# A change to a kernel

A Trainium2 kernel in raw Bass. Each change is traced through the code before it is run; then its result is given, and at the end why.

## The inputs

From the reference program:

~~~python
D_MODEL = 1024
BATCH = 1
SEQ = 256
DEPTH = 1
DEC_BATCH = 1
DEC_SEQ = 256
PAST_LEN = 128
N_MOD = 6
D_SGU = D_MODEL
CHUNK = 128
SGU_HEADS = D_SGU // 128
SGU_HEAD_DIM = D_SGU // SGU_HEADS
D_POOL = D_MODEL
POOL_WINDOWS = (2, 4, 8, 16)
POOL_GROUPS = len(POOL_WINDOWS)
POOL_GROUP_DIM = D_POOL // POOL_GROUPS
N_BRANCH = 2
D_IN = 2 * D_SGU + D_POOL + N_BRANCH * D_MODEL
N_GROUPS = 4
EXPERTS_PER_GROUP = 8
N_EXPERTS = N_GROUPS * EXPERTS_PER_GROUP
TOP_K = 2
D_EXPERT = D_MODEL // 2
EXPERT_BLOCK = 128
ALPHA = (2.0 * DEPTH) ** 0.25
BETA = (8.0 * DEPTH) ** -0.25
LN_EPS = 1e-5
kernel_name = "hybrid_sgu_pool_hmoe_encoder"
_drawn_inputs = setup_inputs
def setup_inputs(seed: int = 0) -> dict:
    key = jax.random.key(seed)
    ks = jax.random.split(key, 32)
    def nrm(k, shape, scale):
        return jax.random.normal(k, shape, jnp.float32) * scale
    L, D = DEPTH, D_MODEL
    return {
        "x_prompt": nrm(ks[0], (BATCH, SEQ, D), 1.0),
        "x_sample": nrm(ks[1], (DEC_BATCH, DEC_SEQ, D), 1.0),
        "c_prompt": nrm(ks[2], (BATCH, D), 1.0),
        "c_sample": nrm(ks[3], (DEC_BATCH, D), 1.0),
        "w_mod": nrm(ks[4], (L, D, N_MOD * D), 0.5 * D ** -0.5),
        "b_mod": nrm(ks[5], (L, N_MOD * D), 0.01),
        "w_in": nrm(ks[6], (L, D, D_IN), D ** -0.5),
        "b_in": nrm(ks[7], (L, D_IN), 0.01),
        "w_spatial": nrm(ks[8], (L, SGU_HEADS, CHUNK, CHUNK), CHUNK ** -0.5),
        "b_spatial": 1.0 + nrm(ks[9], (L, SGU_HEADS, CHUNK), 0.1),
        "sgu_g": 1.0 + nrm(ks[10], (L, D_SGU), 0.05),
        "sgu_b": nrm(ks[11], (L, D_SGU), 0.01),
        "w_pool": nrm(ks[12], (L, POOL_GROUPS, POOL_GROUP_DIM, POOL_GROUP_DIM), POOL_GROUP_DIM ** -0.5),
        "pool_scale": 1.0 + nrm(ks[13], (L, D_POOL), 0.05),
        "w_branch_a": nrm(ks[14], (L, D_SGU, D), D_SGU ** -0.5),
        "w_branch_b": nrm(ks[15], (L, D_POOL, D), D_POOL ** -0.5),
        "w_out": nrm(ks[16], (L, D, D), BETA * D ** -0.5),
        "ln1_g": 1.0 + nrm(ks[17], (L, D), 0.05),
        "ln1_b": nrm(ks[18], (L, D), 0.01),
        "w_router_group": nrm(ks[19], (L, D, N_GROUPS), D ** -0.5),
        "b_router_group": nrm(ks[20], (L, N_GROUPS), 0.01),
        "w_router_expert": nrm(ks[21], (L, D, N_EXPERTS), D ** -0.5),
        "b_router_expert": nrm(ks[22], (L, N_EXPERTS), 0.01),
        "w_exp_gate": nrm(ks[23], (L, N_EXPERTS, D, D_EXPERT), D ** -0.5),
        "w_exp_up": nrm(ks[24], (L, N_EXPERTS, D, D_EXPERT), D ** -0.5),
        "w_exp_down": nrm(ks[25], (L, N_EXPERTS, D_EXPERT, D), BETA * D_EXPERT ** -0.5),
        "ln2_g": 1.0 + nrm(ks[26], (L, D), 0.05),
        "ln2_b": nrm(ks[27], (L, D), 0.01),
    }
def setup_inputs(seed=0):
    import zlib
    import numpy as np
    out = dict(_drawn_inputs(seed))
    spreads = {}
    factors = {'b_mod': 8.0,
     'b_in': 8.0,
     'b_spatial': 8.0,
     'sgu_g': 22.994,
     'sgu_b': 64.0,
     'pool_scale': 8.0,
     'ln1_b': 5.219,
     'b_router_group': 57.491,
     'b_router_expert': 51.264,
     'ln2_b': 6.241}
    for name, (base, spread) in spreads.items():
        noise = np.random.default_rng([zlib.crc32(name.encode()), seed]).standard_normal(out[name].shape)
        drawn = base * np.exp(spread * noise) if base else spread * noise
        out[name] = __import__('jax').numpy.asarray(drawn.astype(out[name].dtype))
    for name, factor in factors.items():
        out[name] = (out[name] * factor).astype(out[name].dtype)
    return out
~~~

## The kernel

This version passes the check below. Parts that the changes do not touch are left out, as marked.

~~~python
import concourse.bass as bass
from concourse import mybir
from contextlib import ExitStack
from functools import partial
D = 1024
REQ = 2
SEQ = 256
TOK = REQ * SEQ
KC = D // 128
TILES = TOK // 128
HALF = 64
D_IN = 5 * D
NEXP = 32
NGRP = 4
EPG = NEXP // NGRP
DE = D // 2
FC = DE // 128
CAP = 64
# ... lines 19 to 23 left out
ALPHA = 2.0 ** 0.25
# ... lines 25 to 32 left out
def hybrid_encoder(nc, x_prompt, x_sample, c_prompt, c_sample, w_mod, b_mod, w_in, b_in, w_spatial,
# ... lines 34 to 42 left out
    with ctx:
        base = (nc.sbuf_base + 63) // 64 * 64
        def at(name, shape, dt, off):
            return nc.alloc_sbuf_tensor_at(name, shape, dt, offset=base + off)
        def sem(name):
            return ctx.enter_context(nc.semaphore(name))
        K = 1024
        SLOT = 48 * K
        R0 = 3 * SLOT
        S0 = R0 + 16 * K
        gate_w = [at(f"gate_w{s}", [128, KC, DE], f32, s * SLOT) for s in range(3)]
        up_w = [at(f"up_w{s}", [128, KC, DE], f32, s * SLOT + 16 * K) for s in range(3)]
        down_w = [at(f"down_w{d}", [128, FC, D], f32, d * SLOT + 32 * K) for d in range(2)]
        h2_hi = [at(f"h2_hi{i}", [128, KC, 128], f32r, 2 * SLOT + (32 + 4 * i) * K) for i in range(TILES)]
# ... lines 57 to 93 left out
        res = at("res", [128, TILES, D], f32, R0)
# ... lines 95 to 107 left out
        tab = at("tab", [1, 2, NEXP + 1], i32, S0 + 2528)
        slots = at("slots", [128, CAP], f32, S0 + 2816)
        next_slots = at("next_slots", [128, CAP], f32, S0 + 2048)
        T0 = S0 + 9728
# ... lines 112 to 131 left out
        h2 = [at(f"h2_{i}", [128, KC, 128], f32, T0 + o) for i, o in enumerate((12288, 16384, 20480, 8192))]
        h2_lo = [at(f"h2_lo{i}", [128, KC, 128], f32r, T0 + o) for i, o in enumerate((12288, 16384, 20480, 8192))]
# ... lines 134 to 145 left out
        prod = at("prod", [128, 2, TILES, NEXP], f32, T0 + 4480)
        rounds = at("rounds", [128, 5, NEXP], f32, T0 + 1536)
        before_m = at("before_m", [128, 4, 128], bf16, T0 + 512)
        request_m = at("request_m", [128, 2, 128], bf16, T0 + 5504)
        slot_tmp = at("slot_tmp", [128, 2, CAP], f32, T0 + 3456)
        assert Q0 + 3936 + base <= nc.sbuf_usable_end
# ... lines 152 to 163 stand in the diff
        x_t_x = at("x_t_x", [128, 2, 4, CAP], f32, T0)
        yout_x = at("yout_x", [128, 512], f32, T0 + 4096)
        B = [ctx.enter_context(nc.psum_tensor(f"bank{i}", [128, 512], f32)) for i in range(8)]
# ... lines 167 to 202 left out
        pe_rt = sem("pe_rt")
# ... lines 204 to 220 left out
        pe_out = sem("pe_out")
        dve_mean = sem("dve_mean")
        dve_h2t = sem("dve_h2t")
        act_rt = sem("act_rt")
        act_res = sem("act_res")
# ... lines 226 to 246 left out
        dve_m = sem("dve_m")
        dve_mlo = sem("dve_mlo")
# ... lines 249 to 255 stand in the diff
        act_sel = sem("act_sel")
        pool_pad = sem("pool_pad")
        pool_c = sem("pool_c")
        pool_win = sem("pool_win")
        e_gu = [sem(f"e_gu{s}") for s in range(3)]
        e_half = sem("e_half")
# ... lines 262 to 264 left out
        m_sem = {n: sem("e_" + n) for n in ("sl", "xs", "xr", "xtr", "xt", "gum", "silu", "hid", "htr", "ht", "ym", "yo")}
        x_sem = {n: sem("x_" + n) for n in ("sl", "xs", "xr", "xtr", "xt", "gum", "silu", "hid", "htr", "ht", "ym", "yo")}
        dve_selx = sem("dve_selx")
        f_g = [sem(f"f_g{i}") for i in range(TILES)]
        gum_half = sem("gum_half")
        sp_go = sem("sp_go")
# ... lines 271 to 299 left out
            def sync(self):
                self.e.wait_ge(self.s, self.n)
# ... lines 302 to 304 left out
        def unit_source(u):
            seg, half = u // 2, u % 2
# ... lines 307 to 309 left out
            else:
                src = win_cols(seg, half)
# ... lines 312 to 315 left out
        def gate_src(w, e):
            return w[0, bass.ds(e, 1), :, :].rearrange("a (p k) n -> p (a k) n", p=128)
        def columns_of(e, kc):
# ... lines 319 to 324 stand in the diff
        def _(sp):
            def load_unit(u):
                if u >= 2:
                    sp.wait_ge(dve_wlo, 4 * (u - 1))
                sp.dma_start(raw[:, u % 2, :, :], unit_source(u)).then_inc(s_w[u % 2], 16)
            def load_mod(m):
                sp.wait_ge(pe_mod, m - 1)
                sp.dma_start(modraw[:, m % 2, :, :], mod_source(m)).then_inc(s_m[m % 2], 16)
            for r, x in enumerate((x_prompt, x_sample)):
                sp.dma_start(xin[:, 2 * r:2 * r + 2, :], x[0, :, :].rearrange("(i p) d -> p i d", p=128)).then_inc(s_x[r], 16)
            for m in range(KC):
                if m == 6:
                    sp.dma_start(raw[:, 0, :, 0:256], unit_source(0)[:, :, 0:256]).then_inc(s_wfirst, 16)
                sp.dma_start(modraw0[m][:, :, :], mod_source(m)).then_inc(s_m0[m], 16)
            sp.dma_start(raw[:, 0, :, 256:512], unit_source(0)[:, :, 256:512]).then_inc(s_w[0], 16)
# ... lines 340 to 363 left out
            sp.wait_ge(pe_rt, 2 * TILES)
            load_down(1, 1)
            def next_gate_up(e, s):
                done = sp.value_load(tab[0:1, 1, bass.ds(e - 2, 1)], min_val=0, max_val=16)
                sp.wait_ge(m_sem["gum"], e - 2)
                sp.sem_inc(sp_go, 1)
                sp.wait_ge(x_sem["gum"], done + 1)
                sp.sem_inc(sp_go, 1)
                load_gate_up(e, s)
            def next_down(e, d):
                done = sp.value_load(tab[0:1, 1, bass.ds(e - 1, 1)], min_val=0, max_val=16)
                sp.wait_ge(m_sem["ym"], e - 1)
                sp.sem_inc(sp_go, 1)
                sp.wait_ge(x_sem["ym"], done + 1)
# ... lines 378 to 396 stand in the diff
                next_gate_up(e, e % 3)
                next_down(e, e % 2)
            for i, written, count in ((0, pool_f, 1), (2, f_o, 2), (1, pool_f, 2)):
                sp.wait_ge(written, count)
                for r, y in enumerate((y_prompt, y_sample)):
                    sp.dma_start(y[0, HALF * i:HALF * i + HALF, :], y_second[i][HALF * r:HALF * r + HALF, :]).then_inc(s_out, 16)
            sp.wait_ge(f_o, 4)
            last = TILES - 1
            sp.dma_start(y_prompt[0, HALF * last:HALF * last + HALF, :], y_second[last][0:HALF, :]).then_inc(s_out, 16)
            sp.wait_ge(s_out, 32 * TILES)
        @block.gpsimd
        def _(pool):
# ... lines 409 to 417 left out
            for kc in H_POOL:
                for r in range(REQ):
                    half = slice(SEQ * r, SEQ * r + SEQ)
# ... lines 421 to 487 left out
            for r in range(REQ):
                pool.dma_start(scale2_bc[HALF * r:HALF * r + HALF, :],
# ... lines 490 to 495 stand in the diff
                pool.dma_start(round_y[bass.ds(row, rows), 0:512], y[0:rows, :]).then_inc(done, 16)
                pool.dma_start(round_y[bass.ds(row, rows), 512:1024], y[64:64 + rows, :]).then_inc(done, 16)
            def turns_of(e):
                more = pool.value_load(tab[0:1, 0, bass.ds(e, 1)], min_val=0, max_val=7)
                first = pool.value_load(tab[0:1, 1, bass.ds(e, 1)], min_val=0, max_val=FURTHER)
                return more, first
            def further_rounds(e, more, first):
                def store_further(r):
                    turn = pool.snap(e + 1 + first + r)
                    pool.wait_ge(x_sem["yo"], first + r + 2)
                    pool.sem_inc(pool_go, 1)
# ... lines 507 to 515 left out
                pool.wait_ge(m_sem["yo"], e + 1)
# ... lines 517 to 540 left out
        def _(pe):
            def mm(out, lhsT, rhs, start=True, stop=True):
                return pe.matmul(out, lhsT, rhs, start=start, stop=stop, skip_group_check=True)
# ... lines 544 to 559 left out
            for i in range(TILES):
# ... lines 561 to 563 left out
                for kc in range(KC):
                    bank = B[2 * (i % 2) + kc // 4]
# ... lines 566 to 625 left out
            def pooled(g):
# ... lines 627 to 634 left out
                for o in range(2):
                    cols = slice(128 * o, 128 * o + 128)
# ... lines 637 to 687 left out
            def out_half(i, c):
                bank = B[2 * (i % 2) + c]
# ... lines 690 to 759 left out
            def count(first, last, lhsT, src, start=False, stop=False):
# ... lines 761 to 763 left out
            count(0, 4, nothing, 0, start=True)
            count(0, 3, before, 1)
            for back in range(1, TILES):
                count(back, 3, behind, 1)
                count(0, 3 - back, ahead, 1 + back)
            for i in range(TILES):
                x = count(4, 4, every, 1 + i, stop=(i == TILES - 1))
            x.then_inc(pe_lg, 1)
# ... lines 772 to 786 stand in the diff
                return x
            def x_transposes(rows, bank, chunks=range(4)):
# ... lines 789 to 801 stand in the diff
                pe.sem_inc(pe_go, 1)
                view = hd[CAP:128, :].rearrange("c (p f) -> c f p", f=FC)
                for fc in range(FC):
                    x = pe.transpose(bank[:, CAP * fc:CAP * fc + CAP], view[:, fc, :], ident[CAP:128, CAP:128])
                x.then_inc(sm["htr"], 1)
            def down(ht, d, bank, chunks):
                for fc in chunks:
# ... lines 809 to 826 stand in the diff
                        x = mm(B[2][:, 256 * (kc % 2):256 * (kc % 2) + 256], piece[i][:, kc, :], sel_group[:, i, :, :].rearrange("p a s -> p (a s)"),
# ... lines 828 to 842 stand in the diff
                pe.wait_ge(e_dn[d], 16 * (e // 2 + 1))
                if e == 0:
                    pe.wait_ge(act_rt, 2 * TILES + 1)
                else:
# ... lines 847 to 890 stand in the diff
                    pair_begun(n)
                if e == NEXP - 2:
                    pe.wait_ge(act_res, 1)
# ... lines 894 to 896 left out
                main_transposes(e)
# ... lines 898 to 903 left out
            def other_turns_ended(e):
                ahead = pe.value_load(tab[0:1, 1, e:e + 1], min_val=0, max_val=FURTHER)
                pe.wait_ge(x_sem["yo"], ahead + 1)
                pe.sem_inc(pe_go, 1)
            def expert(e):
# ... lines 909 to 912 left out
                main_gate_up(e)
                joined_again(pe, f"pe_{e}")
            def turns_of(e):
                more = pe.value_load(tab[0:1, 0, bass.ds(e, 1)], min_val=0, max_val=7)
# ... lines 917 to 923 stand in the diff
                selected(sel_x, B[7], 1).then_inc(x_sem["xs"], 1)
            def further_columns(turns):
                pe.wait_ge(x_sem["xr"], turns + 1)
                x_transposes(x_rows_x, B[6]).then_inc(x_sem["xtr"], 1)
            def further_column(kc):
                return x_t_x[:, kc // 4, kc % 4, :]
            def further_gate_up(e, turns):
                pe.wait_ge(x_sem["xt"], turns + 1)
                gate_up(further_column, e % 3, B[4], x_sem)
            def further_transposes(turns):
                pe.wait_ge(x_sem["hid"], turns + 1)
                h_transposes(sg_hid, B[7], x_sem)
            def further_down(e, turns):
                pe.wait_ge(x_sem["ht"], turns + 1)
                down(hid_t_x, e % 2, B[5], range(FC)).then_inc(x_sem["ym"], 1)
            def further_round(e, turns):
                further_selected(turns, x_sem["sl"], turns + 1)
# ... lines 941 to 944 left out
            def with_further(e):
# ... lines 946 to 955 left out
                if e > 2:
                    main_down(e - 1)
                for n in pairs[1:]:
                    pair_begun(n)
# ... lines 960 to 966 stand in the diff
                pe.wait_ge(e_dn[e % 2], 16 * (e // 2 + 1))
                further_down(e, first)
# ... lines 969 to 971 left out
                if e == NEXP - 1:
                    pe.wait_ge(act_res, 1)
# ... lines 974 to 977 left out
            def residual(i, c):
                mm(sums[i][c][:, :], ident, res[:, i, 512 * c:512 * c + 512], start=True, stop=False)
            def last_rows(i):
                for c in range(2):
                    rows = slice(CAP * c, CAP * c + CAP)
                    x = mm(sums[i][c][:, :], last_t[rows, i, :], yout[1][rows, :], start=False, stop=True)
# ... lines 984 to 999 stand in the diff
            residual(0, 0)
            residual(0, 1)
            main_transposes(NEXP - 1)
            main_down(NEXP - 1)
            pe.wait_ge(act_sel, 1)
            pe.wait_ge(m_sem["yo"], NEXP)
# ... lines 1006 to 1024 left out
        def _(act):
            def copy(out, in_, scale=1.0):
                return act.activation(out, in_, ACT.Copy, scale=scale)
# ... lines 1028 to 1052 left out
            for kc in H_ORDER:
                if kc == H_ORDER[0]:
                    act.wait_ge(dve_aff, 1)
                    for r in range(REQ):
                        x = act.activation(h_hi[:, kc, SEQ * r:SEQ * r + SEQ], n_t[:, kc, SEQ * r:SEQ * r + SEQ], ACT.Identity,
                                           scale=scale1p[:, kc, r:r + 1], bias=mod_t[:, 0, kc, r:r + 1])
# ... lines 1059 to 1088 left out
            def pool_evac(g):
                for o in range(2):
# ... lines 1091 to 1093 left out
                    act.activation(g32[o][:, :], MX[o][:, :], ACT.Copy,
                                   scale=pcol[:, 40 + 2 * g + o:41 + 2 * g + o]).then_inc(act_pt, 1)
# ... lines 1096 to 1186 left out
            def chunk_order(i):
                act.wait_ge(dve_h2, i + 1)
                copy(h2[i][:, :, :], z_row[i % 2][:, :].rearrange("t (p k) -> t k p", k=KC)).then_inc(act_h2, 1)
# ... lines 1190 to 1200 left out
                h2_columns(2, hb, (B[2], B[3]))
            deviation2(3)
# ... lines 1203 to 1208 stand in the diff
            act.wait_ge(dve_st, 3)
# ... lines 1210 to 1227 stand in the diff
            def hid_columns(sm, bank, ht, n):
# ... lines 1229 to 1235 stand in the diff
            act.sem_inc(x_sem["yo"], 1)
            def turns_of(e):
                more = act.value_load(tab[0:1, 0, bass.ds(e, 1)], min_val=0, max_val=7)
                first = act.value_load(tab[0:1, 1, bass.ds(e, 1)], min_val=0, max_val=FURTHER)
                return more, first
            def further_rows(turns):
                act.wait_ge(x_sem["xs"], turns + 1)
                copy(x_rows_x[0:CAP, :], B[6][0:CAP, :])
                copy(x_rows_x[CAP:128, :], B[7][CAP:128, :]).then_inc(x_sem["xr"], 1)
            def further_round(turns):
                further_rows(turns)
# ... lines 1247 to 1253 stand in the diff
                    act.wait_ge(pe_sel, 1)
                    copy(last_t[:, :, :].rearrange("p i n -> p (i n)"), B[2][:, :]).then_inc(act_sel, 1)
            def columns_ended(e):
                hid_columns(m_sem, B[3], hid_t, e)
                for n in pairs_selected(e):
                    pair_columns(n)
            def with_further(e):
# ... lines 1261 to 1264 left out
                gate_silu(x_sem, B[4], sg_hid, first, 1)
                hid_columns(x_sem, B[7], hid_t_x, first)
                with act.If(more > 1):
# ... lines 1268 to 1289 stand in the diff
                if e > 2:
# ... lines 1291 to 1298 stand in the diff
            act.activation(fin[:, 4, 0:1], eps_col[:, :], ACT.Sqrt).then_inc(act_sq, 1)
            def second_scaled(i):
                act.wait_ge(f_g[i], 32)
                copy(y_second[i][:, :], y_second[i][:, :], scale=route_w[:, 1, i:i + 1]).then_inc(f_s, 1)
# ... lines 1303 to 1307 left out
            def deviation(i):
# ... lines 1309 to 1311 left out
                act.activation(fin[:, 4, i:i + 1], fin[:, 3, i:i + 1], ACT.Sqrt, bias=eps_col[:, :], scale=1.0 / D).then_inc(act_sq, 1)
            sums = ((B[6], B[7]), (B[2], B[4]), (B[0], B[3]), (B[1], B[5]))
            def normed(i):
                act.wait_ge(f_nb, 1)
                for c in range(2):
                    act.activation(sums[i][c][:, :], y_first[i][:, 512 * c:512 * c + 512], ACT.Identity,
                                   scale=fin[:, 6, i:i + 1], bias=fin[:, 8, i:i + 1]).then_inc(f_u, 1)
# ... lines 1319 to 1329 left out
            last = TILES - 1
# ... lines 1331 to 1338 left out
        def _(dve):
# ... lines 1340 to 1390 left out
            def modulated(kc):
                for r in range(REQ):
                    half = slice(SEQ * r, SEQ * r + SEQ)
# ... lines 1394 to 1464 left out
            for n in range(8):
# ... lines 1466 to 1475 left out
                if n == 3:
                    dve.wait_ge(dve_row, 2)
                    for j in range(2):
                        rows = modrow[32 * j:32 * j + 2, 2, :]
# ... lines 1480 to 1645 left out
            dve.tensor_tensor(q1[:, 11, :], q1[:, 13, :], q1[:, 10, :], ALU.subtract).then_inc(dve_st, 1)
# ... lines 1647 to 1651 left out
            def slots_by_tile(w):
                return slots[:, :].rearrange("p (a n) -> p a n", a=1).broadcast_to([128, w, CAP])
            def chosen_pair(out, columns):
                return dve.tensor_tensor(out[:, :, :, :],
                                         slots[:, :].rearrange("p (i a s) -> p i a s", i=1, a=1).broadcast_to([128, TILES, 2, CAP]),
                                         columns.rearrange("p a (i s) -> p i a s", s=1).broadcast_to([128, TILES, 2, CAP]), ALU.is_equal)
            def chosen_rows(out, column):
                return dve.tensor_tensor(out, slots_by_tile(TILES),
# ... lines 1660 to 1667 stand in the diff
                link(dve.tensor_tensor(prod[:, :, :, :], onehot[:, :, :, :],
                                       place[:, :, :].rearrange("p (a i) n -> p a i n", a=1).broadcast_to([128, 2, TILES, NEXP]), ALU.mult))
# ... lines 1670 to 1672 left out
            dve.wait_ge(act_rt, 2 * TILES + 1)
            link(dve.tensor_reduce(q1[:, 14, :], q1[:, 2:6, :].rearrange("p g i -> p i g"), AX.X, ALU.add))
            dve.wait_ge(act_rt, 2 * TILES + 2)
# ... lines 1676 to 1701 left out
            def columns_in(xt, bank):
                return dve.tensor_copy(xt, bank[:, :].rearrange("p (k c s) -> p c k s", k=4, c=2))
# ... lines 1704 to 1727 left out
                dve.wait_ge(x_sem["yo"], turns + 1)
                dve.wait_ge(dve_gx, 6 * turns + 2)
                chosen_pair(sel_x, column.rearrange("p (a i) -> p a i", a=1).broadcast_to([128, 2, TILES])).then_inc(x_sem["sl"], 1)
            def further_columns(turns):
                dve.wait_ge(x_sem["xtr"], turns + 1)
                columns_in(x_t_x[:, :, :, :], B[6]).then_inc(x_sem["xt"], 1)
            def further_gate(e, turns):
                dve.tensor_scalar(side[:, 0, 3:4], n0[:, e:e + 1], -0.5, None, ALU.is_gt).then_inc(dve_gx, 1)
                dve.tensor_scalar(side[:, 1, 3:4], n0[:, e:e + 1], -0.5, None, ALU.is_le).then_inc(dve_gx, 1)
                dve.wait_ge(x_sem["yo"], turns + 1)
                dve.wait_ge(x_st, 32 * turns + 16)
                gate_of_slots(yout_x, dve_gx, 6 * turns + 4, side[:, 0, 3:4], side[:, 1, 3:4])
            def further_hidden(turns):
                dve.wait_ge(x_sem["silu"], turns + 1)
                dve.tensor_tensor(sg_hid[CAP:128, :], B[4][CAP:128, :], sg_hid[0:CAP, :], ALU.mult).then_inc(x_sem["hid"], 1)
            def further_out(turns):
                dve.wait_ge(x_sem["ym"], turns + 2)
                dve.tensor_tensor(yout_x[:, :], B[5][:, :], yout_x[:, :], ALU.mult).then_inc(x_sem["yo"], 1)
            def further_round(e, turns):
                further_chosen(e, turns)
                further_columns(turns)
                further_gate(e, turns)
# ... lines 1750 to 1756 stand in the diff
                                  ALU.is_equal).then_inc(m_sem["sl"], 1)
            def sides(e):
                w = min(3, NEXP - e)
                dve.tensor_scalar(side[:, 0, 0:w], n0[:, e:e + w], -0.5, None, ALU.is_gt).then_inc(dve_g, 1)
# ... lines 1761 to 1767 stand in the diff
                    dve.wait_ge(y_st[s], 16 * (e // 3))
                gate_of_slots(yout[s], dve_g, 2 * (e // 3 + 1) + 2 * e, side[:, 0, s:s + 1], side[:, 1, s:s + 1])
            def next_group(e):
                if e % 4 == 3 and e + 5 < NEXP:
                    chosen_group(e + 5)
            def out_rows(e):
                s = e % 3
                dve.wait_ge(m_sem["ym"], e + 1)
                dve.tensor_tensor(yout[s][:, :], B[1][:, :], yout[s][:, :], ALU.mult).then_inc(m_sem["yo"], 1)
# ... lines 1777 to 1782 left out
                dve.wait_ge(m_sem["yo"], e + 1)
# ... lines 1784 to 1793 left out
            def with_further(e):
# ... lines 1795 to 1799 left out
                dve.wait_ge(dve_selx, e)
                further_counted(e)
                dve.wait_ge(dve_gx, 6 * first + 2)
                dve.sem_inc(x_sem["sl"], 1)
                further_gate(e, first)
                further_hidden(first)
                further_out(first)
                with dve.If(more > 1):
# ... lines 1808 to 1842 stand in the diff
                parted(dve, f"dve_{e}", more)
                if e > 2:
# ... lines 1845 to 1852 stand in the diff
            sums = ((B[6], B[7]), (B[2], B[4]), (B[0], B[3]), (B[1], B[5]))
            def joined(i):
# ... lines 1855 to 1963 left out
~~~

## The check

Each version is built for the chip and then run in the instruction-level simulator with its race detector on. The run must end, and the outputs must be finite and agree with the reference within bounds. A version can fail by a data race, a semaphore race, a deadlock, NaN or inf, wrong values, a read of memory that it has not written, or a refusal by the build. The simulator fills memory that was never written with NaN and refuses most reads of bytes that still belong to an earlier tile.

## Change 1, to the kernel above

~~~diff
--- before.py
+++ after.py
@@ -152,12 +152,14 @@
         x_by_expert = at("x_by_expert", [128, 4, KC, CAP], f32, T0 + 24576)
         x_by_pair = at("x_by_pair", [128, 4, 4, 2, CAP], f32, T0 + 24576)
         x_rows = at("x_rows", [128, 512], f32, S0 + 5632)
+        x_rows_b = at("x_rows_b", [128, 512], f32, S0 + 3584)
         hid_t = at("hid_t", [128, FC, CAP], f32, S0 + 512)
         sel = at("sel", [128, TILES, 2, CAP], f32r, T0 + 32768)
         sel_group = at("sel_group", [128, TILES, 4, CAP], f32r, T0 + 32768)
         slot_of = at("slot_of", [128, NEXP, TILES], f32, S0 + 1536)
         hid_t_x = at("hid_t_x", [128, FC, CAP], f32, T0)
         sg_hid = at("sg_hid", [128, DE], f32, T0 + 36864)
+        sg_second = at("sg_second", [128, DE], f32, T0 + 34816)
         sel_x = at("sel_x", [128, TILES, 2, CAP], f32r, T0)
         yout = [at(f"yout{i}", [128, 512], f32, o) for i, o in enumerate((T0 + 2048, S0 + 3584, S0 + 5632))]
         x_rows_x = at("x_rows_x", [128, 512], f32, T0)
@@ -249,7 +251,8 @@
         dve_h2 = sem("dve_h2")
         act_h2 = sem("act_h2")
         act_h2hi = sem("act_h2hi")
-        dve_h2lo = sem("dve_h2lo")
+        pool_h2hi = sem("pool_h2hi")
+        pool_h2lo = sem("pool_h2lo")
         dve_rt = sem("dve_rt")
         dve_sel = sem("dve_sel")
         pe_sel = sem("pe_sel")
@@ -319,6 +322,10 @@
             if e // 4 % 2 == 0:
                 return x_by_expert[:, e % 4, kc, :]
             return x_by_pair[:, kc // 2, e % 4, kc % 2, :]
+        def gate_bank(e):
+            return B[2] if e == 1 else B[0]
+        def hid_of(e):
+            return sg_second if e == 1 else sg_hid
         def pairs_selected(e):
             return {2: (0, 1), 3: (2, 3)}.get(e, (e,) if 4 <= e < NEXP - 4 else ())
         @block.sync
@@ -378,19 +385,19 @@
                 sp.sem_inc(sp_go, 1)
                 load_down(e, d)
             sp.wait_ge(dve_rt, 2)
-            for e in range(3, NEXP - 2):
-                if e == 3:
-                    done = sp.value_load(tab[0:1, 1, 1:2], min_val=0, max_val=16)
-                    for first, freed, loaded in ((0, gum_half, e_half), (2, m_sem["gum"], e_gu[0])):
-                        sp.wait_ge(freed, 1)
-                        sp.sem_inc(sp_go, 1)
-                        sp.wait_ge(x_sem["gum"], done + 1)
-                        sp.sem_inc(sp_go, 1)
-                        for tile, w in ((gate_w[0], w_exp_gate), (up_w[0], w_exp_up)):
-                            for k in (first, first + 4):
-                                sp.dma_start(tile[:, k:k + 2, :], gate_src(w, 3)[:, k:k + 2, :]).then_inc(loaded, 16)
-                else:
-                    next_gate_up(e, e % 3)
+            done = sp.value_load(tab[0:1, 1, 1:2], min_val=0, max_val=16)
+            for half, freed, loaded in ((slice(0, KC // 2), gum_half, e_half), (slice(KC // 2, KC), m_sem["gum"], e_gu[0])):
+                sp.wait_ge(freed, 1)
+                sp.sem_inc(sp_go, 1)
+                sp.wait_ge(x_sem["gum"], done + 1)
+                sp.sem_inc(sp_go, 1)
+                for tile, w in ((gate_w[0], w_exp_gate), (up_w[0], w_exp_up)):
+                    sp.dma_start(tile[:, half, :], gate_src(w, 3)[:, half, :]).then_inc(loaded, 16)
+            next_gate_up(4, 1)
+            next_down(2, 0)
+            next_down(3, 1)
+            for e in range(5, NEXP - 2):
+                next_gate_up(e, e % 3)
                 next_down(e - 1, (e - 1) % 2)
             next_down(29, 1)
             for e in (30, 31):
@@ -490,6 +497,16 @@
                                mod_rows_d[1, r, :, :].rearrange("c n -> (c n)").partition_broadcast(HALF)).then_inc(s_mod2, 16)
                 pool.dma_start(shift2_bc[HALF * r:HALF * r + HALF, :],
                                mod_rows_d[2, r, :, :].rearrange("c n -> (c n)").partition_broadcast(HALF)).then_inc(s_mod2, 16)
+            pool.wait_ge(pe_out, 2 * TILES)
+            for i in range(TILES):
+                if i < 2:
+                    pool.wait_ge(act_h2, i + 1)
+                    pool.tensor_copy(h2_hi[i][:, :, :], h2[i][:, :, :]).then_inc(pool_h2hi, 1)
+                    pool.wait_ge(pool_h2hi, i + 1)
+                else:
+                    pool.wait_ge(act_h2hi, i - 1)
+                pool.wait_ge(pe_rt, 2 * i + 2)
+                pool.tensor_tensor(h2_lo[i][:, :, :], h2[i][:, :, :], h2_hi[i][:, :, :].bitcast(f32), ALU.subtract).then_inc(pool_h2lo, 1)
             pool.wait_ge(dve_rt, 2)
             def store(y, turn, done, rows):
                 row = turn * CAP
@@ -772,15 +789,8 @@
             for i in range(TILES):
                 x = mm(B[6][:, 256:256 + NEXP], first_half, both[:, 1 + i, :], start=(i == 0), stop=(i == TILES - 1))
             x.then_inc(pe_lg, 1)
-            def selected_alone(a, bank, chunks):
-                cols = slice(128 * chunks.start, 128 * chunks.stop)
-                for i in range(TILES):
-                    for c in range(2):
-                        piece = h2[i][:, 4 * c + chunks.start:4 * c + chunks.stop, :].rearrange("p k n -> p (k n)")
-                        x = mm(bank[CAP * c:CAP * c + CAP, cols], sel[:, i, a, :].bitcast(f32), piece, start=(i == 0), stop=(i == TILES - 1))
-                return x
-            def selected(chosen, bank, c):
-                for i in range(TILES):
+            def selected(chosen, bank, c, tiles=range(TILES)):
+                for i in tiles:
                     for piece in (h2_hi, h2_lo):
                         x = mm(bank[:, :], chosen[:, i, :, :].rearrange("p a s -> p (a s)"), piece[i][:, 4 * c:4 * c + 4, :].rearrange("p k n -> p (k n)"),
                                start=(i == 0 and piece is h2_hi), stop=(i == TILES - 1 and piece is h2_lo))
@@ -789,13 +799,15 @@
                 for k in chunks:
                     x = pe.transpose(bank[:, 128 * k:128 * k + 128], rows[:, 128 * k:128 * k + 128], ident)
                 return x
-            def gate_up(xt, s, bank, sm, halves=None, order=range(KC), half_done=None):
-                for n, kc in enumerate(order):
-                    if halves is not None and n == KC // 2:
+            def gate_up(xt, s, bank, sm, halves=None, half_done=None, ahead_of=None):
+                for kc in range(KC):
+                    if ahead_of is not None and kc == ahead_of[0]:
+                        ahead_of[1]()
+                    if halves is not None and kc == KC // 2:
                         pe.wait_ge(*halves)
-                    mm(bank[0:CAP, :], xt(kc), gate_w[s][:, kc, :], start=(n == 0), stop=(n == KC - 1))
-                    x = mm(bank[CAP:128, :], xt(kc), up_w[s][:, kc, :], start=(n == 0), stop=(n == KC - 1))
-                    if half_done is not None and n == KC // 2 - 1:
+                    mm(bank[0:CAP, :], xt(kc), gate_w[s][:, kc, :], start=(kc == 0), stop=(kc == KC - 1))
+                    x = mm(bank[CAP:128, :], xt(kc), up_w[s][:, kc, :], start=(kc == 0), stop=(kc == KC - 1))
+                    if half_done is not None and kc == KC // 2 - 1:
                         x.then_inc(half_done, 1)
                 x.then_inc(sm["gum"], 1)
             def h_transposes(hd, bank, sm):
@@ -809,18 +821,9 @@
                     mm(bank[0:CAP, :], ht[:, fc, :], down_w[d][:, fc, 0:512], start=(fc == 0), stop=(fc == FC - 1))
                     x = mm(bank[CAP:128, :], ht[:, fc, :], down_w[d][:, fc, 512:1024], start=(fc == 0), stop=(fc == FC - 1))
                 return x
-            def select_next(e):
-                if e == 0:
-                    pe.wait_ge(m_sem["sl"], 2)
-                    selected_alone(1, B[2], slice(0, 4)).then_inc(m_sem["xs"], 1)
-                elif e == 1:
-                    pe.wait_ge(dve_h2lo, TILES)
-                    pe.wait_ge(m_sem["sl"], 3)
-                    selected(sel, B[2], 0).then_inc(m_sem["xs"], 1)
-                    selected(sel, B[4], 1).then_inc(m_sem["xs"], 1)
-            def next_columns(e):
-                pe.wait_ge(m_sem["xr"], e + 3)
-                x_transposes(x_rows, B[2]).then_inc(m_sem["xtr"], 1)
+            def first_columns(half):
+                pe.wait_ge(m_sem["xr"], half + 1)
+                x_transposes((x_rows, x_rows_b)[half], B[4 + half]).then_inc(m_sem["xtr"], 1)
             def chunk_selected(kc, tiles):
                 for i in tiles:
                     for piece in (h2_hi, h2_lo):
@@ -828,15 +831,15 @@
                                start=(i == 0 and piece is h2_hi), stop=(i == TILES - 1 and piece is h2_lo))
                 return x
             def pair_begun(n):
-                pe.wait_ge(m_sem["sl"], 4 + n // 4)
-                pe.wait_ge(m_sem["xt"], 5 + n)
+                pe.wait_ge(m_sem["sl"], 3 + n // 4)
+                pe.wait_ge(m_sem["xt"], 4 + n)
                 chunk_selected(2 * (n % 4), range(TILES))
                 chunk_selected(2 * (n % 4) + 1, range(2))
             def pair_ended(n):
                 chunk_selected(2 * (n % 4) + 1, range(2, TILES)).then_inc(m_sem["xs"], 1)
             def main_transposes(e):
                 pe.wait_ge(m_sem["hid"], e + 1)
-                h_transposes(sg_hid, B[3], m_sem)
+                h_transposes(hid_of(e), B[3], m_sem)
             def main_down(e):
                 d = e % 2
                 pe.wait_ge(m_sem["ht"], e + 1)
@@ -847,44 +850,54 @@
                     pe.wait_ge(m_sem["yo"], e)
                 down(hid_t, d, B[1], range(FC // 2))
                 if e == 1:
-                    pe.wait_ge(m_sem["xr"], 5)
+                    pe.wait_ge(m_sem["xr"], 4)
                     x_transposes(x_rows, B[4]).then_inc(m_sem["xtr"], 1)
                 down(hid_t, d, B[1], range(FC // 2, FC)).then_inc(m_sem["ym"], 1)
             def gate_up_landed(e):
                 s = e % 3
                 if e == 3:
-                    pe.wait_ge(e_half, 64)
-                pe.wait_ge(e_gu[s], 32 * (e // 3 + 1) + (32 if s == 0 and e >= 3 else 0))
+                    pe.wait_ge(e_half, 32)
+                pe.wait_ge(e_gu[s], 32 * (e // 3 + 1))
             def main_gate_up(e):
                 s = e % 3
                 last = e == NEXP - 1
                 if last:
-                    pe.wait_ge(e_half, 96)
+                    pe.wait_ge(e_half, 64)
                 else:
                     gate_up_landed(e)
                 if e == 0:
                     pe.wait_ge(m_sem["xt"], 1)
-                    gate_up(partial(columns_of, e), s, B[0], m_sem, halves=(m_sem["xt"], 2), order=(0, 1, 4, 5, 2, 3, 6, 7), half_done=gum_half)
+                    gate_up(partial(columns_of, e), s, gate_bank(e), m_sem, halves=(m_sem["xt"], 2), half_done=gum_half, ahead_of=(2, partial(first_columns, 1)))
+                elif e == 1:
+                    pe.wait_ge(m_sem["xt"], 2)
+                    gate_up(partial(columns_of, e), s, gate_bank(e), m_sem, ahead_of=(KC // 2, partial(main_transposes, 0)))
                 else:
-                    pe.wait_ge(m_sem["xt"], 3 if e == 1 else 5 + 4 * (e // 4))
-                    gate_up(partial(columns_of, e), s, B[0], m_sem, halves=(e_gu[s], 32 * (e // 3 + 1)) if last else None)
+                    pe.wait_ge(m_sem["xt"], 4 + 4 * (e // 4))
+                    gate_up(partial(columns_of, e), s, gate_bank(e), m_sem, halves=(e_gu[s], 32 * (e // 3 + 1)) if last else None)
                 if last:
                     pe.wait_ge(dve_sel, 6)
                     for i in range(TILES):
                         x = pe.transpose(B[2][:, 128 * i:128 * i + 128], sel_last[:, i, :, :].rearrange("p a c -> p (a c)"), ident)
                     x.then_inc(pe_sel, 1)
-            def first_experts(e):
-                main_gate_up(e)
-                select_next(e)
-                main_transposes(e)
-                next_columns(e)
-                main_down(e)
-                if e == 0:
-                    pe.wait_ge(dve_rt, 2)
+            def turns_in_place(e):
                 more, first = turns_of(e)
                 with pe.If(more > 0):
                     with pe.Fori(0, more) as r:
                         further_round(e, pe.snap(first + r))
+            def first_experts():
+                main_gate_up(0)
+                main_gate_up(1)
+                main_down(0)
+                pe.wait_ge(dve_rt, 2)
+                turns_in_place(0)
+                pe.wait_ge(m_sem["sl"], 2)
+                selected(sel, B[4], 0).then_inc(m_sem["xs"], 1)
+                selected(sel, B[0], 1).then_inc(m_sem["xs"], 1)
+                main_transposes(1)
+                pe.wait_ge(m_sem["xr"], 3)
+                x_transposes(x_rows, B[2]).then_inc(m_sem["xtr"], 1)
+                main_down(1)
+                turns_in_place(1)
             def rest(e):
                 pairs = pairs_selected(e)
                 for n in pairs[0:1]:
@@ -917,7 +930,7 @@
                 first = pe.value_load(tab[0:1, 1, bass.ds(e, 1)], min_val=0, max_val=16)
                 return more, first
             def further_selected(turns, chosen, count):
-                pe.wait_ge(dve_h2lo, TILES)
+                pe.wait_ge(pool_h2lo, TILES)
                 pe.wait_ge(x_sem["yo"], turns + 1)
                 pe.wait_ge(chosen, count)
                 selected(sel_x, B[6], 0)
@@ -960,7 +973,7 @@
                     pair_ended(n)
                 gate_up_landed(e)
                 if e == NEXP - 1:
-                    pe.wait_ge(e_half, 96)
+                    pe.wait_ge(e_half, 64)
                 further_gate_up(e, first)
                 main_gate_up(e)
                 further_transposes(first)
@@ -984,16 +997,16 @@
                 x.then_inc(f_z, 1)
             pe.wait_ge(act_h2, TILES)
             mm(B[0][:, 0:256], ident, cst[:, 0:256])
+            pe.wait_ge(pool_h2lo, TILES)
             pe.wait_ge(m_sem["sl"], 1)
-            for h in range(2):
-                selected_alone(0, B[2 + h], slice(2 * h, 2 * h + 2)).then_inc(m_sem["xs"], 1)
-            for h in range(2):
-                pe.wait_ge(m_sem["xr"], h + 1)
-                x_transposes(x_rows, B[4 - 2 * h], range(2 * h, 2 * h + 2)).then_inc(m_sem["xtr"], 1)
+            selected(sel, B[2], 0).then_inc(m_sem["xs"], 1)
+            selected(sel, B[3], 1, range(2))
+            pe.wait_ge(act_rt, 2 * TILES + 1)
+            first_columns(0)
+            selected(sel, B[3], 1, range(2, TILES)).then_inc(m_sem["xs"], 1)
             pe.sem_inc(x_sem["ym"], 1)
             pe.sem_inc(x_sem["gum"], 1)
-            for e in range(2):
-                first_experts(e)
+            first_experts()
             for e in range(2, NEXP):
                 expert(e)
             other_turns_ended(NEXP)
@@ -1203,6 +1216,9 @@
             chunk_order(2)
             h2_columns(3, 0, (B[4], B[5]))
             chunk_order(3)
+            for i in (2, 3):
+                act.wait_ge(act_h2, i + 1)
+                copy(h2_hi[i][:, :, :], h2[i][:, :, :]).then_inc(act_h2hi, 1)
             act.wait_ge(pe_lg, TILES + 1)
             copy(gate2_half[0][:, :], B[5][:, :])
             copy(gate2_half[1][:, :], B[1][:, :]).then_inc(act_rt, 1)
@@ -1210,18 +1226,14 @@
             act.activation(q1[:, 2:6, :].rearrange("p k i -> p (k i)"), q1[:, 6:10, :].rearrange("p k i -> p (k i)"), ACT.Exp).then_inc(act_rt, 1)
             act.wait_ge(dve_st, 4)
             act.activation(q1[:, 12, :], q1[:, 11, :], ACT.Exp).then_inc(act_rt, 1)
-            def rows_in(count, bank):
-                act.wait_ge(m_sem["xs"], count)
-                copy(x_rows[:, :], bank[:, :]).then_inc(m_sem["xr"], 1)
-            for h in range(2):
-                act.wait_ge(m_sem["xs"], h + 1)
-                copy(x_rows[:, 256 * h:256 * h + 256], B[2 + h][:, 256 * h:256 * h + 256]).then_inc(m_sem["xr"], 1)
-            for h in range(2):
-                act.wait_ge(m_sem["xtr"], h + 1)
-                copy(x_by_expert[:, 0, :, :].rearrange("p (c k) s -> p c k s", c=2)[:, :, 2 * h:2 * h + 2, :],
-                     B[4 - 2 * h][:, 256 * h:256 * h + 256].rearrange("p (k c s) -> p c k s", k=2, c=2)).then_inc(m_sem["xt"], 1)
+            def columns_in(xt, bank):
+                return copy(xt, bank[:, :].rearrange("p (k c s) -> p c k s", k=4, c=2))
+            for half, rows in enumerate((x_rows, x_rows_b)):
+                act.wait_ge(m_sem["xs"], half + 1)
+                copy(rows[:, :], B[2 + half][:, :]).then_inc(m_sem["xr"], 1)
+                act.wait_ge(m_sem["xtr"], half + 1)
+                columns_in(x_by_expert[:, 0:2, 4 * half:4 * half + 4, :], B[4 + half]).then_inc(m_sem["xt"], 1)
             act.activation(fin[:, 4, 0:1], eps_col[:, :], ACT.Silu)
-            copy(res[:, :, :], res[:, :, :], scale=ALPHA).then_inc(act_res, 1)
             def gate_silu(sm, bank, sgb, n, ones):
                 act.wait_ge(sm["gum"], n + ones + 1)
                 act.activation(sgb[0:CAP, :], bank[0:CAP, :], ACT.Silu).then_inc(sm["silu"], 1)
@@ -1229,7 +1241,7 @@
                 act.wait_ge(sm["htr"], n + 1)
                 copy(ht[:, :, :].rearrange("p f c -> p (f c)"), bank[:, 0:FC * CAP]).then_inc(sm["ht"], 1)
             def pair_columns(n):
-                act.wait_ge(m_sem["xs"], 6 + n)
+                act.wait_ge(m_sem["xs"], 5 + n)
                 p = n % 4
                 out = x_by_pair[:, p, :, :, :] if n // 4 % 2 == 0 else x_by_expert[:, :, 2 * p:2 * p + 2, :]
                 copy(out, B[2][:, :].rearrange("p (c a s) -> p a c s", c=2, a=4)).then_inc(m_sem["xt"], 1)
@@ -1247,7 +1259,7 @@
                 gate_silu(x_sem, B[4], sg_hid, turns, 1)
                 hid_columns(x_sem, B[7], hid_t_x, turns)
             def main_silu(e):
-                gate_silu(m_sem, B[0], sg_hid, e, 0)
+                gate_silu(m_sem, gate_bank(e), hid_of(e), e, 0)
                 if e == NEXP - 1:
                     for j, row in enumerate((ln2_g, ln2_b)):
                         act.dma_start(ln2_bc[:, j, :], row[0, :].partition_broadcast(128)).then_inc(s_ln2, 16)
@@ -1268,22 +1280,25 @@
                     with act.Fori(1, more) as r:
                         further_round(act.snap(first + r))
                 main_silu(e)
-            def first_experts(e):
-                if e == 0:
-                    act.wait_ge(dve_rt, 2)
-                main_silu(e)
-                rows_in(e + 3, B[2])
-                hid_columns(m_sem, B[3], hid_t, e)
-                if e == 0:
-                    for i in range(TILES):
-                        copy(h2_hi[i][:, :, :], h2[i][:, :, :]).then_inc(act_h2hi, 1)
-                else:
-                    act.wait_ge(m_sem["xtr"], 4)
-                    rows_in(5, B[4])
+            def turns_in_place(e):
                 more, first = turns_of(e)
                 with act.If(more > 0):
                     with act.Fori(0, more) as r:
                         further_round(act.snap(first + r))
+            def first_experts():
+                act.wait_ge(dve_rt, 2)
+                main_silu(0)
+                copy(res[:, :, :], res[:, :, :], scale=ALPHA).then_inc(act_res, 1)
+                hid_columns(m_sem, B[3], hid_t, 0)
+                main_silu(1)
+                turns_in_place(0)
+                act.wait_ge(m_sem["xs"], 3)
+                copy(x_rows[:, :], B[4][:, :]).then_inc(m_sem["xr"], 1)
+                hid_columns(m_sem, B[3], hid_t, 1)
+                act.wait_ge(m_sem["xs"], 4)
+                act.wait_ge(m_sem["xtr"], 3)
+                copy(x_rows[:, :], B[0][:, :]).then_inc(m_sem["xr"], 1)
+                turns_in_place(1)
             def expert(e):
                 more = act.value_load(tab[0:1, 0, bass.ds(e, 1)], min_val=0, max_val=7)
                 parted(act, f"act_{e}", more)
@@ -1291,8 +1306,7 @@
                     columns_ended(e - 1)
                 main_silu(e)
                 joined_again(act, f"act_{e}")
-            for e in range(2):
-                first_experts(e)
+            first_experts()
             for e in range(2, NEXP):
                 expert(e)
             columns_ended(NEXP - 1)
@@ -1660,8 +1674,7 @@
                                          slot_of[:, column, :].rearrange("p (i a) -> p i a", a=1).broadcast_to([128, TILES, CAP]), ALU.is_equal)
             link(dve.scalar_tensor_tensor(out=slot_of[:, :, :], in0=B[7][:, 0:NEXP * TILES].rearrange("p (i n) -> p n i", i=TILES), scalar=1.0,
                                           in1=both[:, 1:, :].rearrange("p i n -> p n i"), op0=ALU.add, op1=ALU.mult))
-            for a in range(2):
-                chosen_rows(sel[:, :, a, :], a).then_inc(m_sem["sl"], 1)
+            chosen_pair(sel, slot_of[:, 0:2, :]).then_inc(m_sem["sl"], 1)
             def positions(first_rows, out):
                 link(dve.tensor_tensor(place[:, :, :], B[7][:, 0:NEXP * TILES].rearrange("p (i n) -> p i n", i=TILES),
                                        first_rows.rearrange("p (a n) -> p a n", a=1).broadcast_to([128, TILES, NEXP]), ALU.add))
@@ -1750,7 +1763,7 @@
                 further_hidden(turns)
                 further_out(turns)
             def chosen_group(first):
-                dve.wait_ge(m_sem["xs"], 1 + first)
+                dve.wait_ge(m_sem["xs"], first)
                 dve.tensor_tensor(sel_group[:, :, :, :],
                                   slots[:, :].rearrange("p (i a s) -> p i a s", i=1, a=1).broadcast_to([128, TILES, 4, CAP]),
                                   slot_of[:, first:first + 4, :].rearrange("p a (i s) -> p i a s", s=1).broadcast_to([128, TILES, 4, CAP]),
@@ -1761,7 +1774,7 @@
                 dve.tensor_scalar(side[:, 1, 0:w], n0[:, e:e + w], -0.5, None, ALU.is_le).then_inc(dve_g, 1)
             def hidden(e):
                 dve.wait_ge(m_sem["silu"], e + 1)
-                dve.tensor_tensor(sg_hid[CAP:128, :], B[0][CAP:128, :], sg_hid[0:CAP, :], ALU.mult).then_inc(m_sem["hid"], 1)
+                dve.tensor_tensor(hid_of(e)[CAP:128, :], gate_bank(e)[CAP:128, :], hid_of(e)[0:CAP, :], ALU.mult).then_inc(m_sem["hid"], 1)
             def gate_rows(e):
                 s = e % 3
                 if e >= 3:
@@ -1808,35 +1821,33 @@
                     with dve.Fori(1, more) as r:
                         further_round(e, dve.snap(first + r))
                 hidden(e)
-            def first_experts(e):
-                if e == 0:
-                    hidden(e)
-                    dve.wait_ge(dve_rt, 2)
-                    dve.wait_ge(act_rt, 2 * TILES + 1)
-                    ch.sync()
-                    sides(e)
-                    gate_rows(e)
-                    dve.wait_ge(m_sem["xtr"], 3)
-                    columns_in(x_by_expert[:, 1, :, :].rearrange("p (c k) s -> p c k s", c=2), B[2]).then_inc(m_sem["xt"], 1)
-                    chosen_pair(sel, slot_of[:, 2:4, :]).then_inc(m_sem["sl"], 1)
-                    for i in range(TILES):
-                        dve.wait_ge(act_h2hi, i + 1)
-                        dve.tensor_tensor(h2_lo[i][:, :, :], h2[i][:, :, :], h2_hi[i][:, :, :].bitcast(f32), ALU.subtract).then_inc(dve_h2lo, 1)
-                    out_rows(e)
-                else:
-                    dve.tensor_scalar(next_slots[:, :], slots[:, :], float(CAP), None, ALU.add).then_inc(dve_selx, 1)
-                    hidden(e)
-                    dve.wait_ge(m_sem["yo"], e)
-                    gate_rows(e)
-                    for half, bank in enumerate((B[2], B[4])):
-                        dve.wait_ge(m_sem["xtr"], 4 + half)
-                        columns_in(x_by_expert[:, 2:4, 4 * half:4 * half + 4, :], bank).then_inc(m_sem["xt"], 1)
-                    chosen_group(4)
-                    out_rows(e)
+            def turns_in_place(e):
                 more, first = turns_of(e)
                 with dve.If(more > 0):
                     with dve.Fori(0, more) as r:
                         further_round(e, dve.snap(first + r))
+            def first_experts():
+                dve.wait_ge(m_sem["xs"], 2)
+                chosen_pair(sel, slot_of[:, 2:4, :]).then_inc(m_sem["sl"], 1)
+                hidden(0)
+                dve.wait_ge(dve_rt, 2)
+                dve.wait_ge(act_rt, 2 * TILES + 1)
+                ch.sync()
+                sides(0)
+                gate_rows(0)
+                hidden(1)
+                out_rows(0)
+                turns_in_place(0)
+                dve.tensor_scalar(next_slots[:, :], slots[:, :], float(CAP), None, ALU.add).then_inc(dve_selx, 1)
+                dve.wait_ge(m_sem["yo"], 1)
+                gate_rows(1)
+                for half, bank in enumerate((B[2], B[4])):
+                    dve.wait_ge(m_sem["xtr"], 3 + half)
+                    columns_in(x_by_expert[:, 2:4, 4 * half:4 * half + 4, :], bank).then_inc(m_sem["xt"], 1)
+                dve.wait_ge(m_sem["htr"], 2)
+                chosen_group(4)
+                out_rows(1)
+                turns_in_place(1)
             def expert(e):
                 more = dve.value_load(tab[0:1, 0, bass.ds(e, 1)], min_val=0, max_val=7)
                 further_ahead(e)
@@ -1845,8 +1856,7 @@
                     rows_ended(e - 1)
                 hidden(e)
                 joined_again(dve, f"dve_{e}")
-            for e in range(2):
-                first_experts(e)
+            first_experts()
             dve.wait_ge(m_sem["yo"], 2)
             for e in range(2, NEXP):
                 expert(e)
~~~

### Trace

1. Hunks in order.
 - Memory: `x_rows_b` at S0+3584 and `sg_second` at T0+34816, both [128,512] f32 (2048 B).
 - Semaphores: `dve_h2lo` becomes `pool_h2hi` and `pool_h2lo`. `gate_bank(1)` is B[2], `hid_of(1)` is `sg_second`.
 - SP: expert 3's loads become contiguous halves; `next_gate_up(4)`, `next_down(2)` and `next_down(3)` are hoisted.
 - Pool: makes `h2_hi` 0 and 1 and all of `h2_lo`.
 - PE: the first two experts are selected as one pair (B[2], B[3]), transposed to B[4], B[5]; gate-up 1 encloses transposes 0; counts of `sl`, `xs`, `xr`, `xt` fall by one.
 - Act: makes `h2_hi` 2 and 3, evacuates the columns, `res` scaling moves.
 - DVE: one `chosen_pair`, then `first_experts` flattened.

2. New addresses. `x_rows_b` spans S0+3584..5632, the same bytes as `yout[1]`. `gate_rows(1)` writes `yout[1]` after `m_sem["yo"]` 1. That follows down 0, hence gate-up 0, hence `first_columns(1)`, which read `x_rows_b`. Ordered. `slots` at S0+2816 takes 256 B; `next_slots` S0+2048..2304; `tab` S0+2528 takes 264 B to 2792. None reaches 3584. `x_rows` S0+5632 equals `yout[2]`, as before.
 `sg_second` spans T0+34816..36864. `sel` starts at T0+32768 with 4·2·64·4 = 2048 B, ending at 34816. `sel_group` takes 4096 B, ending at 36864, so it overlaps `sg_second` exactly. `chosen_group(4)` writes it after `m_sem["htr"]` 2, whose PE transposes 1 read `sg_second`. It also waits `xs` ≥ 4 for `sel`. The wait covers both.

3. Selection counts. `sl`: first pair 1, second pair 2, group 4 gives 3. PE waits 1, 2, and `3 + n // 4`. `xs`: 1, 2 (first pair), 3, 4 (second), then pair n gives 5+n, matching `5 + n`. `chosen_group(first)` waits `xs` ≥ first: for 4, four; for 8, pair 3 gives 8. Matches. `xr`: Act 1, 2, 3, 4; PE waits 1, 2, 3, 4. `xtr`: 1, 2 first; 3, 4 second; DVE waits 3 and 4. `xt`: Act 1, 2; DVE 3, 4; pair n gives 5+n. `pair_begun(n)` waits 4+n: for n=0, the evacuations of B[2] and B[4] are done. Gate-up e waits `4 + 4*(e//4)`: e=2 gives 4, e=4 gives 8 (pairs 0..3). Consistent.

4. Can increments of one semaphore race across engines? `xt` 1, 2 come from Act, and 3 from DVE after `xtr` 3. `xtr` 3 follows main transposes 1 in PE, after gate-up 1, which waited `xt` 2. Ordered.

5. Bank accesses, startup. B[2], B[3] receive selection. Earlier users: `h2_columns(2, hb, (B[2], B[3]))` and `h2_columns(3, 0, (B[4], B[5]))`, with Act reading B[5] for `gate2_half[0]` and B[1] for `gate2_half[1]` under `act_rt`. PE waits `act_rt` ≥ 2*TILES+1 before `first_columns(0)` writes B[4], so the B[5] copy is complete (its increment is on the next, in-order Act copy). What reads B[2], B[3] earlier is hidden; `sl` 1 follows the router counts, which follow all router matmuls.
 Selection B[3] in two parts: `start=(i == 0 and piece is h2_hi)` only on tile 0, `stop` on tile 3; between lie transposes in B[4], another bank. Accumulation survives.

6. Does Act's read of B[2] collide with PE on B[3]? Different banks. Act copies B[2] to `x_rows` after `xs` 1. Then Act waits `xtr` 1, which PE issues at `first_columns(0)` after `xr` 1: available before the second part. Act evacuates B[4], then waits `xs` 2, copies B[3], `xr` 2; PE is in gate-up 0, chunks 0,1 in B[0], needing `xt` 1. Then at kc=2 `first_columns(1)` writes B[5], `xtr` 2; Act gives `xt` 2; PE waits that at kc=4. No cycle. `mm(B[0][:, 0:256]...)` before is the same engine.

7. Gate-up 1 into B[2]: Act's read of B[2] precedes `xr` 1. At kc=4 `main_transposes(0)` waits `hid` 1. DVE `hidden(0)` waits `silu` 1 after Act `main_silu(0)`, which waits `dve_rt` 2. Who produces `dve_rt` 2? The DVE. In the new order DVE runs `wait_ge(xs,2)`, `chosen_pair`, `hidden(0)`, then `wait_ge(dve_rt, 2)`. The old one also had `hidden(0)` before `dve.wait_ge(dve_rt, 2)`, and old Act waited `dve_rt` before `main_silu(0)`, so the table work stands earlier in DVE. B[3] for htr: Act's B[3] read precedes `xr` 2, which PE waited. `hid_columns(0)` on Act comes after `res` scaling, before `main_silu(1)`; PE's `htr` 1 is inside gate-up 1, ahead of `gum` 2. No cycle.

8. Down 0 on PE: `ht` 1, `e_dn`, `act_rt` 2*TILES+1; B[1]. DVE: `hidden(0)`, sides, `gate_rows(0)`, `hidden(1)` (needs `silu` 2, from gum 2, before down 0), `out_rows(0)` needs `ym` 1. PE needs nothing of it until `turns_in_place`. Act: `main_silu(1)`, `turns_in_place(0)`. The order holds. `yout[0]` at T0+2048 against `sg_hid`: no overlap.

9. Does `gate_rows(0)` collide with a bank? `gate_of_slots` is left out and is unchanged. Its count `2 * (e // 3 + 1) + 2 * e` presumes `sides` increments and two per expert: unchanged order.

10. `sel` second write: DVE waits `xs` 2, set at the end of all first-pair matmuls. Ordered WAR. `sg_hid` rewritten? Expert 1 uses `sg_second`; `sg_hid` is next written by a further round or expert 2. For `turns_in_place(0)`, a further round's gate-up goes after `main_transposes(0)` in PE. Fine. A further round's `hid_t_x`, `sel_x`, `x_t_x` at T0 and `x_rows_x` are unchanged. B[6], B[7] and B[4], B[5] hold nothing live then: Act read B[4], B[5] before `xt` 2. B[2] gate 1, though, was read by `hidden(1)`.

11. Second pair: PE writes B[4] and B[0] after down 0. B[0] was read by `hidden(0)`, and `hid` 1 was waited. B[4]: `xt` 1 or a further round's `x_sem["gum"]`→DVE. After a further round, PE ended with `further_down`, which follows `hid`. Then `main_transposes(1)` waits `hid` 2, writing B[3]; Act's `hid_columns(0)` read B[3] before `ht` 1. B[2] gets transposes of `x_rows` after `main_transposes(1)`, so `hid` 2 covers B[2]. `x_rows` write by Act for `xs` 3: earlier reader `first_columns(0)`, with `xtr` 1 waited. Act then `hid_columns(1)` overwrites `hid_t`: reader down 0 on PE precedes the transposes of `htr` 2. Act waits `xs` 4, `xtr` 3, copies B[0] to `x_rows`. PE's down 1 first half, `yo` 1, then `xr` 4, B[4]. DVE waits `xtr` 3, then 4, evacuates B[2], B[4]; gate_rows(1) before. B[4] rewritten after Act's copy of it by `xr` 3. Gate-up 2 writes B[0] after `xr` 4. Holds.

12. `h2` pieces. Pool copies tile 0 and 1 to `h2_hi` after `pe_out` 2*TILES; these bytes sit at 2*SLOT+32K..48K, whose earlier tenants are hidden; Act previously wrote them much later, after `dve_rt` 2. Could something in that interval still use them? `h2_hi0..3` lie above `up_w[2]`'s end at 2*SLOT+32K. The `pe_out` wait shows a tenant read by PE's output product. It is the chosen guard; Act's `h2_hi` 2, 3 follow `act_h2` 4, later still and after `pe_out` through the residual norm.
 `h2_lo[i]` overwrites `h2[i]` in place; the readers of fp32 `h2` are the router matmuls, guarded by `pe_rt` 2i+2, and the old `selected_alone`, removed. Is `pe_rt` two per tile? SP's `wait_ge(pe_rt, 2 * TILES)` fits. But does each tile's pair complete before the next's? `h2_columns(3, 0, ...)` follows in Act order; `act_h2hi` is awaited before Pool writes 2 and 3. Same-engine read after write for 0 and 1 is closed by `pool.wait_ge(pool_h2hi, i + 1)`.

13. PE's `pool_h2lo` ≥ 4 covers `h2_hi` 0, 1 transitively, and 2, 3 through `act_h2hi`. `act_h2hi` threshold `i - 1`: 1 and 2. Fine. Pool elementwise on SBUF f32r outputs: the old code wrote such outputs on Act and DVE. Does Pool round a f32 to f32r on write? The Trainium skill does not say. If `h2_hi` were unrounded, `h2_lo` would be zero and precision alone could suffer. Pool's queue: could Pool block before PE? Its waits `pe_out`, `act_h2`, `pe_rt` come from work not needing later Pool steps; `s_mod2` DMAs precede.

14. SP. `gum_half` now covers kc 0..3, loads write halves 0..3 and 4..7; two DMAs each, 32 on `e_half`. PE waits 32 and 64 for the later half load of expert 31, formerly 64 and 96: consistent if that adds 32. `e_gu[0]`: expert 0's 32, expert 3's 32 gives 64 = 32*(1+1); expert 30: 32*11. Expert 31 uses slot 1: 32*11. Consistent. SP order: expert 3's load waits `x_sem["gum"]` by `done`=tab[1]; `next_gate_up(4,1)` waits main gum 2, tab[2]; `next_down(2,0)` waits ym 1, `next_down(3,1)` ym 2. Previously `next_down(2)` came first after expert 3's load. Now `next_gate_up(4)` waits `x_sem["gum"]` for tab[2], expert 1's further rounds too. Do those need anything of SP still unissued? Expert 1's rounds use `e_dn[1]` and slot 1, loaded early. No deadlock.

15. `act_res`: `copy(res)` moved after `main_silu(0)`; PE waits it only at the end. `res` at R0 is not in the new regions. DVE's `next_slots` at S0+2048 is written after `turns_in_place(0)`, as it was after expert 0's further rounds before, same relative tenancy as `slot_of` S0+1536..2048. `act_sel`, `pe_sel` untouched.

16. Weighing: the counts and bank hand-offs close. The riskiest new access is Pool's early `h2_hi`/`h2_lo` write, closed by `pool.wait_ge(pe_out, 2 * TILES)` and `pool.wait_ge(pe_rt, 2 * i + 2)`; the unseen tenants of those bytes are the remaining doubt. The forecast is a pass.

Verdict before the run: it passes the check (chance of passing: 70 in 100).

### Result

The version passed the check.

## Why change 1 passed

A near version failed with a data race:

~~~text
RaceCondition: Single-core race (core 0)
WRITE(h2_lo0_163) without proper synchronization with prior op READ(h2_0_159) which is PE instruction #1796, but this WRITE is only synchronized with PE instructions through #1795.
Prior Instruction I-4989 :  PE Matmult wait:S[act_h2]>=1 out=[dt.float32@bank4_set:[[512, 128], [1, 128]]] in=[dt.float32@cst_121_set:[[608, 128], [1, 128]], dt.float32@h2_0_159_set:[[1024, 128], [1, 128]]] start_tensor_calc=True stop_tensor_calc=True is_transpose=True tile_size=(128, 128) tile_position=(0, 0) 
[cut]
~~~

From that version to this one:

~~~diff
--- before.py
+++ after.py
@@ -506,4 +506,5 @@
                 else:
                     pool.wait_ge(act_h2hi, i - 1)
+                pool.wait_ge(pe_rt, 2 * i + 2)
                 pool.tensor_tensor(h2_lo[i][:, :, :], h2[i][:, :, :], h2_hi[i][:, :, :].bitcast(f32), ALU.subtract).then_inc(pool_h2lo, 1)
             pool.wait_ge(dve_rt, 2)
~~~

The place most likely to break is Pool's new in-place split. `h2[i]` and `h2_lo[i]` are allocated at the same offsets, (12288, 16384, 20480, 8192) from `T0`, so the `pool.tensor_tensor` that writes `h2_lo[i]` destroys the float32 `h2[i]`. PE still reads those bytes. For tile 0 the other waits are `pe_out` at 8, `act_h2` at 1 and `pool_h2hi` at 1. They show that `h2` is written and copied, not that PE has finished reading it.

`pool.wait_ge(pe_rt, 2 * i + 2)` adds that. The near version differs only in this line, and its message names the pair: the write of `h2_lo0_163` against a read of `h2_0_159` by PE #1796, a transpose into bank 4 that waits only for `act_h2`>=1. The write was ordered only through #1795. The rule, from the message, is that a write must be ordered after every earlier read of its bytes. The increments of `pe_rt` are left out; that they follow these reads is inferred from the pass.

In the earlier kernel DVE wrote `h2_lo` after `act_h2hi`, which Act raised only after `main_silu(0)` and a wait on `xs` 3. PE raises `xs` 3, and the `gum` that `main_silu(0)` waits for, after the transposes in its queue, and the Trainium skill states that matmuls complete in program order.

The trace in hindsight. Step 12 decided it, by quoting the wait on `pe_rt` beside the in-place write. One slip there. "the readers of fp32 `h2` are the router matmuls": the named reader is a PE transpose, `is_transpose=True`. "Act's `h2_hi` 2, 3 follow `act_h2` 4" holds only of their place in the queue: the printed waits are 3 and 4, and what orders both copies after the residual norm is the wait for `dve_h2` 4 in `chunk_order(3)`, which stands ahead of them. Steps 5, 9 and 12 lean on left-out lines (earlier users of B[2] and B[3], `gate_of_slots`, earlier tenants of `h2_hi`, increments of `pe_rt`). The pass settles these for the simulator, and step 13's doubt about Pool's `f32r` output to the extent that the values met the bounds; on a chip, not run.

To carry over. When an in-place split that overwrites its source moves earlier or to another engine, check that the writer waits for the last reader of the old bytes, since semaphores of the producers alone do not cover it.
